# A change to a kernel

A Trainium2 kernel in Tile for eight cores. Each change is traced through the code before it is run; then its result is given, and at the end why.

## The inputs

From the reference program:

~~~python
D_MODEL = 1024
BATCH = 1
SEQ = 512
DEPTH = 1
CONV_DIM = 512
CONV_WIDTH = 3
N_HEADS = 16
N_KV_HEADS = 4
HEAD_DIM = 64
GROUP = N_HEADS // N_KV_HEADS
CMP_LEN = 32
CMP_STRIDE = 16
CMP_HIDDEN = 256
SEL_LEN = 64
SEL_TOP = 16
WINDOW = 512
Q_BLOCK = 64
N_NSA_BRANCHES = 3
D_FF = -(-8 * D_MODEL // (3 * 256)) * 256
EPS = 1e-6
Q_COLS = N_HEADS * HEAD_DIM
KV_COLS = N_KV_HEADS * HEAD_DIM
IN_SIZES = (CONV_DIM, CONV_DIM, CONV_DIM, Q_COLS,
            KV_COLS, KV_COLS, KV_COLS, KV_COLS, KV_COLS, KV_COLS,
            N_NSA_BRANCHES * N_HEADS, D_MODEL, D_MODEL)
IN_COLS = sum(IN_SIZES)
kernel_name = "hybrid_shortconv_nsa_gated_merge"
_drawn_inputs = setup_float32
def setup_float32(seed: int = 0) -> dict:
    key = jax.random.key(0)
    ks = jax.random.split(key, 20)
    L = DEPTH
    nrm = lambda k, shape, fan_in: jax.random.normal(k, shape, jnp.float32) * (fan_in ** -0.5)
    gain = lambda k, shape: 1.0 + 0.05 * jax.random.normal(k, shape, jnp.float32)
    return {
        "x": jax.random.normal(ks[0], (BATCH, SEQ, D_MODEL), jnp.float32),
        "w_in": nrm(ks[1], (L, D_MODEL, IN_COLS), D_MODEL),
        "conv_w": nrm(ks[2], (L, CONV_WIDTH, CONV_DIM), CONV_WIDTH),
        "w_conv_out": nrm(ks[3], (L, CONV_DIM, D_MODEL), CONV_DIM),
        "cmp_pos_k": 0.1 * jax.random.normal(ks[4], (L, CMP_LEN, HEAD_DIM), jnp.float32),
        "cmp_w1_k": nrm(ks[5], (L, CMP_LEN * HEAD_DIM, CMP_HIDDEN), CMP_LEN * HEAD_DIM),
        "cmp_w2_k": nrm(ks[6], (L, CMP_HIDDEN, HEAD_DIM), CMP_HIDDEN),
        "cmp_pos_v": 0.1 * jax.random.normal(ks[7], (L, CMP_LEN, HEAD_DIM), jnp.float32),
        "cmp_w1_v": nrm(ks[8], (L, CMP_LEN * HEAD_DIM, CMP_HIDDEN), CMP_LEN * HEAD_DIM),
        "cmp_w2_v": nrm(ks[9], (L, CMP_HIDDEN, HEAD_DIM), CMP_HIDDEN),
        "w_attn_out": nrm(ks[10], (L, Q_COLS, D_MODEL), Q_COLS),
        "w_o": nrm(ks[11], (L, D_MODEL, D_MODEL), D_MODEL),
        "g_mix": gain(ks[12], (L, D_MODEL)),
        "g_ffn": gain(ks[13], (L, D_MODEL)),
        "w_gate": nrm(ks[14], (L, D_MODEL, D_FF), D_MODEL),
        "w_up": nrm(ks[15], (L, D_MODEL, D_FF), D_MODEL),
        "w_down": nrm(ks[16], (L, D_FF, D_MODEL), D_FF),
        "g_final": gain(ks[17], (D_MODEL,)),
    }
def setup_float32(seed=0):
    import zlib
    import numpy as np
    out = dict(_drawn_inputs(seed))
    spreads = {}
    factors = {'cmp_pos_k': 32.685, 'cmp_pos_v': 3.527}
    for name, (base, spread) in spreads.items():
        noise = np.random.default_rng([zlib.crc32(name.encode()), seed]).standard_normal(out[name].shape)
        drawn = base * np.exp(spread * noise) if base else spread * noise
        out[name] = __import__('jax').numpy.asarray(drawn.astype(out[name].dtype))
    for name, factor in factors.items():
        out[name] = (out[name] * factor).astype(out[name].dtype)
    return out
def setup_inputs():
    return {k: jnp.asarray(v).astype(jnp.bfloat16) for k, v in setup_float32(0).items()}
~~~

## The kernel

This version passes the check below.

~~~python
from concourse import mybir
import concourse.bass as bass
from concourse.libnrt import PhysicalAddress, get_dma_mask_from_physical, logical_to_physical_core_id
from concourse.masks import make_identity, make_causal_mask
ACT = mybir.ActivationFunctionType
ALU = mybir.AluOpType
AX = mybir.AxisListType
BF = mybir.dt.bfloat16
F32 = mybir.dt.float32
I32 = mybir.dt.int32
ALL8 = ("core_a", "core_b", "hbm")
G8 = [list(range(8))]
EPS = 1e-6
NEG = -1.0e30
def input_shard_spec():
    return {
        "w_gate": (None, None, ALL8),
        "w_up": (None, None, ALL8),
        "w_down": (None, ALL8, None),
    }
def kernel(tc, ins, outs):
    nc = tc.nc
    out = outs[0]
    x = ins["x"]
    win = ins["w_in"]
    PE, DVE, SC, GP, SP = nc.tensor, nc.vector, nc.scalar, nc.gpsimd, nc.sync
    pid = nc.partition_id()
    kvh = pid // 2
    with tc.sbuf_pool(name="cst", bufs=1) as C, tc.sbuf_pool(name="wk", bufs=2) as W, \
            tc.sbuf_pool(name="tiny", bufs=4) as T, \
            tc.psum_pool(name="p2", bufs=2) as P, tc.psum_pool(name="p1", bufs=1) as P1:
        def bank(tag, shape=(128, 512), dt=F32):
            return (P if tag in ("pp", "s", "st") else P1).tile(list(shape), dt, name="b_" + tag, tag=tag)
        gm = C.tile([8, 128], BF, name="gm")
        gf = C.tile([8, 128], BF, name="gf")
        pos = C.tile([32, 128], BF, name="pos")
        xtt = C.tile([128, 4, 1024], BF, name="xtt", tag="xt")
        xt = [xtt[:, t, :] for t in range(4)]
        SP.dma_start(out=xt[0], in_=x[0, 0:128, :])
        SP.dma_start(out=gm[:], in_=ins["g_mix"][0, :].rearrange("(k p) -> k p", p=128))
        for t in range(1, 4):
            SP.dma_start(out=xt[t], in_=x[0, 128 * t:128 * (t + 1), :])
        def wload(dst, start, n):
            SP.dma_start(out=dst, in_=win[0, :, bass.ds(start, n)].rearrange("(k p) f -> p k f", p=128))
        wq = C.tile([128, 8, 128], BF, name="wq", tag="x_a")
        wkk = C.tile([128, 8, 128], BF, name="wkk", tag="x_b")
        wvg = C.tile([128, 8, 134], BF, name="wvg")
        wg48 = C.tile([128, 8, 48], BF, name="wg48")
        wcv = C.tile([128, 8, 128], BF, name="wcv", tag="x_c")
        wcb = C.tile([128, 8, 128], BF, name="wcb", tag="x_d")
        wh = C.tile([128, 8, 64], BF, name="wh")
        wgc = C.tile([128, 8, 128], BF, name="wgc", tag="x_e")
        wga = C.tile([128, 8, 128], BF, name="wga", tag="x_f")
        w1 = [C.tile([128, 16, 256], BF, name=f"w1{n}", tag=f"w1{n}") for n in "kv"]
        w2 = [C.tile([128, 2, 64], BF, name=f"w2{n}") for n in "kv"]
        wload(wkk[:, :, 0:64], 3072 + kvh * 64, 64)
        wload(wkk[:, :, 64:128], 3584 + kvh * 64, 64)
        wload(wq[:], 1536 + pid * 128, 128)
        wload(wcv[:, :, 0:64], 2560 + kvh * 64, 64)
        wload(wcv[:, :, 64:128], 2816 + kvh * 64, 64)
        wload(wvg[:, :, 0:64], 3328 + kvh * 64, 64)
        wload(wvg[:, :, 64:128], 3840 + kvh * 64, 64)
        wload(wg48[:], 4096, 48)
        SP.dma_start(out=gf[:], in_=ins["g_ffn"][0, :].rearrange("(k p) -> k p", p=128))
        SP.dma_start(out=pos[0:16, :], in_=ins["cmp_pos_k"][0].rearrange("(j p) d -> j (p d)", p=2))
        SP.dma_start(out=pos[16:32, :], in_=ins["cmp_pos_v"][0].rearrange("(j p) d -> j (p d)", p=2))
        wload(wh[:], 1024 + pid * 64, 64)
        for i, n in enumerate("kv"):
            SP.dma_start(out=w1[i][:], in_=ins[f"cmp_w1_{n}"][0].rearrange("(j q) f -> q j f", q=128))
            SP.dma_start(out=w2[i][:], in_=ins[f"cmp_w2_{n}"][0].rearrange("(j q) f -> q j f", q=128))
        wload(wcb[:, :, 0:64], 512 + pid * 64, 64)
        wload(wcb[:, :, 64:128], 0 + pid * 64, 64)
        cw = C.tile([64, 3], BF, name="cw")
        with nc.allow_non_contiguous_dma(reason="192 values"):
            SP.dma_start(out=cw[:], in_=ins["conv_w"][0, :, bass.ds(pid * 64, 64)].rearrange("k c -> c k"))
        wload(wgc[:], 4144 + pid * 128, 128)
        wload(wga[:], 5168 + pid * 128, 128)
        wco = C.tile([64, 8, 1024], BF, name="wco")
        SP.dma_start(out=wco[:], in_=ins["w_conv_out"][0].rearrange("(r p) f -> p r f", p=64))
        xo = C.tile([128, 512], BF, name="xo")
        xr = x[0].rearrange("(t s a) f -> t s a f", s=8, a=16)
        for hf in range(2):
            for t in range(4):
                SP.dma_start(out=xo[64 * hf + 16 * t:64 * hf + 16 * t + 16, :],
                             in_=xr[t, bass.ds(pid, 1), :, 512 * hf:512 * hf + 512].rearrange("s a f -> (s a) f"))
        wao = C.tile([128, 8, 1024], BF, name="wao")
        wo = C.tile([128, 8, 1024], BF, name="wo")
        for hf in range(2):
            SP.dma_start(out=wao[:, 4 * hf:4 * hf + 4, :], in_=ins["w_attn_out"][0, 512 * hf:512 * hf + 512, :].rearrange("(r p) f -> p r f", p=128))
        for hf in range(2):
            SP.dma_start(out=wo[:, 4 * hf:4 * hf + 4, :], in_=ins["w_o"][0, 512 * hf:512 * hf + 512, :].rearrange("(r p) f -> p r f", p=128))
        wg = C.tile([128, 8, 352], BF, name="wg")
        wu = C.tile([128, 8, 352], BF, name="wu")
        wd = C.tile([128, 3, 1024], BF, name="wd")
        gfin = C.tile([128, 256], BF, name="gfin")
        idn = C.tile([128, 128], BF, name="idn")
        make_identity(nc, idn[:])
        warm = C.tile([128, 1], F32, name="warm")
        epst = C.tile([128, 1], F32, name="epst")
        DVE.memset(epst[:], EPS)
        SC.activation(warm[:], epst[:], ACT.Sqrt)
        onesf = C.tile([128, 128], F32, name="onesf")
        DVE.memset(onesf[:], 1.0 / 1024)
        cm = C.tile([128, 128], BF, name="cm")
        make_causal_mask(nc, cm[:], mask_val=NEG)
        cmT = C.tile([128, 128], BF, name="cmT")
        GP.memset(cmT[:], 0.0)
        GP.affine_select(out=cmT[:], in_=cmT[:], compare_op=ALU.is_ge, fill=NEG, base=0, pattern=[[1, 128]], channel_multiplier=-1)
        kaug = [C.tile([66, 512], BF, name=f"kaug{b}") for b in range(2)]
        qaug = [C.tile([66, 512], BF, name=f"qaug{h}") for h in range(2)]
        for b in range(2):
            GP.memset(kaug[b][64:66, :], 0.0)
            GP.affine_select(out=kaug[b][64:66, :], in_=kaug[b][64:66, :], compare_op=ALU.not_equal, fill=1.0,
                             base=-b, pattern=[[0, 512]], channel_multiplier=1)
        vaug = C.tile([128, 2, 4, 65], BF, name="vaug")
        GP.memset(vaug[:], 1.0)
        mc = C.tile([128, 4, 32], F32, name="mc")
        GP.memset(mc[:], 0.0)
        GP.affine_select(out=mc[:], in_=mc[:], compare_op=ALU.is_ge, fill=NEG, base=-31, pattern=[[128, 4], [-16, 32]], channel_multiplier=1)
        vcb = C.tile([64, 128], BF, name="vcb")
        GP.memset(vcb[:], 0.0)
        upad = C.tile([64, 514], BF, name="upad")
        GP.memset(upad[:, 0:2], 0.0)
        quad = C.tile([128, 4, 32], F32, name="quad")
        pairf = C.tile([128, 64], F32, name="pairf")
        def periodic(ap, period, value):
            GP.memset(ap, 0.0)
            for o in range(0, 128, period):
                GP.affine_select(out=ap, in_=ap, compare_op=ALU.not_equal, fill=value, base=-o,
                                 pattern=[[0, n] for n in ap.shape[1:-1]] + [[-1, period]], channel_multiplier=1)
        gmT = C.tile([128, 8], F32, name="gmT")
        gfT = C.tile([128, 8], F32, name="gfT")
        posT = C.tile([128, 32], BF, name="posT")
        nT = C.tile([128, 8, 512], BF, name="nT", tag="big0")
        oT = C.tile([128, 8, 64], BF, name="oT")
        bcv = C.tile([64, 8, 64], BF, name="bcv")
        Gc = C.tile([128, 8, 64], BF, name="Gc")
        Ga = C.tile([128, 8, 64], BF, name="Ga")
        oA = C.tile([128, 8, 64], BF, name="oA")
        bA = C.tile([64, 8, 64], BF, name="bA")
        GcA = C.tile([128, 8, 64], BF, name="GcA")
        GaA = C.tile([128, 8, 64], BF, name="GaA")
        perm = lambda ap: ap.rearrange("p (t s a) -> p t s a", t=4, s=8)
        own = lambda ap: ap.rearrange("p s (t a) -> p t s a", t=4)
        with tc.manual_schedule(engines={mybir.EngineType.PE, mybir.EngineType.DVE, mybir.EngineType.Activation}):
            dum = bank("o")
            def spin(n):
                for _ in range(n):
                    PE.matmul(dum[:, 0:128], lhsT=idn[:], rhs=idn[:], start=True, stop=True)
            spin(14)
            ss = C.tile([128, 4], F32, name="ss")
            pg = bank("m", (128, 64), BF)
            for t in range(4):
                jk = W.tile([128, 1024], BF, name="jk", bufs=1)
                SC.activation(jk[:], xt[t], ACT.Square, accum_out=ss[:, t:t + 1])
                pt = bank("pp" if t % 2 else "s", (128, 8, 128), BF)
                for k in range(8):
                    PE.transpose(pt[:, k, :], xt[t][:, 128 * k:128 * k + 128], idn[:])
                if t == 0:
                    PE.transpose(pg[:, 0:8], gm[:], idn[0:8, 0:8])
                    DVE.tensor_copy(gmT[:], pg[:, 0:8])
                cut = 5 if t == 3 else 8
                DVE.tensor_tensor(nT[:, 0:cut, 128 * t:128 * t + 128], pt[:, 0:cut], gmT[:, 0:cut].unsqueeze(2).to_broadcast([128, cut, 128]), op=ALU.mult)
                for k in range(cut, 8):
                    SC.activation(nT[:, k, 128 * t:128 * t + 128], pt[:, k, :], ACT.Copy, scale=gmT[:, k:k + 1])
                spin(3)
            rv = C.tile([128, 4], F32, name="rv")
            rh = C.tile([128, 4], F32, name="rh")
            SC.activation(rv[:], ss[:], ACT.Sqrt, scale=1.0 / 1024, bias=epst[:])
            DVE.reciprocal(rv[:], rv[:])
            DVE.tensor_scalar(rh[:], rv[:], 0.5, None, op0=ALU.mult)
            SC.activation(warm[:], rh[:, 0:1], ACT.Exp)
            dg = C.tile([128, 4, 128], F32, name="dg", tag="f0")
            for t in range(4):
                DVE.tensor_scalar(dg[:, t], idn[:], rv[:, t:t + 1], 1024.0, op0=ALU.mult, op1=ALU.mult)
            def proj(w, m):
                ps = bank("pp")
                for k in range(8):
                    PE.matmul(ps[0:m, :], lhsT=w[:, k, :], rhs=nT[:, k, :], start=(k == 0), stop=(k == 7))
                return ps
            def mul(out, a, b):
                DVE.tensor_tensor(out, a, b, op=ALU.mult)
            R = C.tile([128, 512], F32, name="R")
            pkk = proj(wkk, 128)
            pR = bank("o")
            for t in range(4):
                PE.matmul(pR[:, 128 * t:128 * t + 128], lhsT=onesf[:], rhs=dg[:, t], start=True, stop=True)
            SC.copy(R[:], pR[:])
            mul(kaug[0][0:64, :], pkk[0:64, :], R[0:64, :])
            mul(kaug[1][0:64, :], pkk[64:128, :], R[64:128, :])
            pq = proj(wq, 128)
            mul(qaug[0][0:64, :], pq[0:64, :], R[0:64, :])
            mul(qaug[1][0:64, :], pq[64:128, :], R[64:128, :])
            periodic(quad[:], 32, 1.0 / 1024)
            periodic(pairf[:], 64, 1.0)
            msum = C.tile([128, 2, 32], BF, name="msum")
            GP.memset(msum[:], 0.0)
            for t in range(2):
                for r in range(8):
                    GP.affine_select(out=msum[:, t, 16 * t:16 * t + 16], in_=msum[:, t, 16 * t:16 * t + 16], compare_op=ALU.not_equal, fill=1.0,
                                     base=-16 * r, pattern=[[-1, 16]], channel_multiplier=1)
            R2 = C.tile([64, 512], F32, name="R2")
            GP.tensor_tensor(R2[:], R[0:64, :], R[0:64, :], op=ALU.mult)
            blk = [C.tile([128, 16, 32], BF, name=f"blk{n}") for n in "kv"]
            gat = C.tile([128, 4, 6], F32, name="gat")
            negm = [C.tile([128, 4, 2], BF, name=f"negm{h}") for h in range(2)]
            osum = C.tile([128, 4, 128], F32, name="osum")
            osb = C.tile([128, 4, 128], BF, name="osb")
            obc = C.tile([128, 4, 2, 64], F32, name="obc")
            kcm = C.tile([64, 32], BF, name="kcm")
            ge = C.tile([128, 4, 32], BF, name="ge")
            z = C.tile([128, 4, 32], F32, name="z")
            pce = C.tile([128, 4, 2, 32], BF, name="pce")
            ic = C.tile([128, 4, 2], F32, name="ic")
            def stage_cv():
                ps = bank("pp")
                for k in range(8):
                    PE.matmul(ps[:], lhsT=wcv[:, k, :], rhs=nT[:, k, :], start=(k == 0), stop=(k == 7))
                    yield
                cvt = C.tile([128, 512], BF, name="cvt")
                mul(cvt[:], ps[:], R[:])
                for i in range(2):
                    src = cvt[64 * i:64 * i + 64, :]
                    for p in range(2):
                        for jj in range(2):
                            ap = src[:, 16 * jj:16 * jj + 496].rearrange("d (n j p) -> d j n p", j=8, p=2)[:, :, :, p]
                            GP.tensor_copy(blk[i][64 * p:64 * p + 64, 8 * jj:8 * jj + 8, 0:31], ap)
            def stage_v():
                DVE.tensor_copy(wvg[:, :, 128:134].rearrange("p k (b h) -> p k b h", h=2),
                                wg48[:].rearrange("p k (b h) -> p k b h", h=16)[:, :, :, bass.ds(2 * pid, 2)])
                for t2 in range(2):
                    pv = bank("m", (128, 2, 134))
                    for t in range(2):
                        for k in range(8):
                            tt = 2 * t2 + t
                            PE.matmul(pv[:, t, :], lhsT=nT[:, k, 128 * tt:128 * tt + 128], rhs=wvg[:, k, :], start=(k == 0), stop=(k == 7))
                            if k % 4 == 3:
                                yield
                    for t in range(2):
                        tt = 2 * t2 + t
                        SC.activation(vaug[:, :, tt, 0:64], pv[:, t, 0:128].rearrange("p (b d) -> p b d", b=2), ACT.Copy, scale=rv[:, tt:tt + 1])
                        SC.activation(gat[:, tt, :], pv[:, t, 128:134], ACT.Tanh, scale=rh[:, tt:tt + 1])
                DVE.tensor_scalar(gat[:], gat[:], 0.5, 0.5, op0=ALU.mult, op1=ALU.add)
            hs = C.tile([64, 512], BF, name="hs")
            bs = C.tile([64, 512], BF, name="bs")
            u0 = C.tile([64, 512], F32, name="u0")
            def stage_h():
                ph = bank("pp")
                for k in range(8):
                    PE.matmul(ph[0:64, :], lhsT=wh[:, k, :], rhs=nT[:, k, :], start=(k == 0), stop=(k == 7))
                    yield
                SC.copy(hs[:], ph[0:64, :])
            def stage_conv():
                pc = bank("pp")
                for k in range(8):
                    PE.matmul(pc[:], lhsT=wcb[:, k, :], rhs=nT[:, k, :], start=(k == 0), stop=(k == 7))
                    yield
                cwf = C.tile([64, 3], F32, name="cwf")
                GP.tensor_copy(cwf[:], cw[:])
                mul(u0[:], pc[0:64, :], hs[:])
                mul(bs[:], pc[64:128, :], R[64:128, :])
                GP.tensor_tensor(upad[:, 2:514], u0[:], R2[:], op=ALU.mult)
                cv = C.tile([64, 512], F32, name="cv")
                DVE.tensor_scalar(cv[:], upad[:, 0:512], cwf[:, 0:1], None, op0=ALU.mult)
                DVE.scalar_tensor_tensor(u0[:], in0=upad[:, 1:513], scalar=cwf[:, 1:2], in1=cv[:], op0=ALU.mult, op1=ALU.add)
                DVE.scalar_tensor_tensor(cv[:], in0=upad[:, 2:514], scalar=cwf[:, 2:3], in1=u0[:], op0=ALU.mult, op1=ALU.add)
                GP.tensor_tensor(own(bcv[:]), perm(cv[:]), perm(bs[:]), op=ALU.mult)
            def stage_gate(w, dst, eng):
                ps = bank("pp")
                for k in range(8):
                    PE.matmul(ps[:], lhsT=w[:, k, :], rhs=nT[:, k, :], start=(k == 0), stop=(k == 7))
                    yield
                tg = W.tile([128, 512], F32, name="tg")
                mul(tg[:], ps[:], R[:])
                SC.activation(tg[:], tg[:], ACT.Tanh, scale=0.5)
                eng.tensor_scalar(own(dst[:]), perm(tg[:]), 0.5, 0.5, op0=ALU.mult, op1=ALU.add)
            def stage_pos():
                pg2 = bank("m", (128, 64), BF)
                PE.transpose(pg2[:, 0:8], gf[:], idn[0:8, 0:8])
                PE.transpose(pg2[:, 32:64], pos[:], idn[0:32, 0:32])
                DVE.tensor_copy(gfT[:], pg2[:, 0:8])
                DVE.tensor_copy(posT[:], pg2[:, 32:64])
                for i in range(2):
                    GP.tensor_copy(blk[i][:, :, 31:32], posT[:, 16 * i:16 * i + 16].unsqueeze(2))
                yield
            def stage_hid(i):
                pc = bank("m", (128, 2, 32))
                for hc in range(2):
                    for j in range(16):
                        PE.matmul(pc[:, hc, :], lhsT=w1[i][:, j, 128 * hc:128 * hc + 128], rhs=blk[i][:, j, :], start=(j == 0), stop=(j == 15))
                        if j % 8 == 7:
                            yield
                pcb = T.tile([128, 2], F32, name="pcb")
                DVE.tensor_copy(pcb[:], pc[:, :, 31])
                DVE.tensor_tensor(z[:, 2 * i:2 * i + 2, :], pc[:], pcb[:].unsqueeze(2).to_broadcast([128, 2, 32]), op=ALU.add)
            def stage_gelu():
                z2 = C.tile([128, 4, 32], F32, name="z2")
                mul(z2[:], z[:], z[:])
                DVE.tensor_scalar(z2[:], z2[:], 0.044715, 1.0, op0=ALU.mult, op1=ALU.add)
                mul(z2[:], z2[:], z[:])
                th = C.tile([128, 4, 32], F32, name="th")
                SC.activation(th[:], z2[:], ACT.Tanh, scale=0.7978845608028654)
                DVE.scalar_tensor_tensor(ge[:], in0=th[:], scalar=1.0, in1=z[:], op0=ALU.add, op1=ALU.mult)
                ge2 = C.tile([128, 2, 2, 32], BF, name="ge2")
                for d in range(2):
                    GP.tensor_copy(ge2[:, :, d, :], ge[:, 2:4, :])
                yield
                yield
                yield
                pk = bank("m", (64, 128))
                for hc in range(2):
                    PE.matmul(pk[:, 0:32], lhsT=w2[0][:, hc, :], rhs=ge[:, hc, :], start=(hc == 0), stop=(hc == 1))
                for hc in range(2):
                    PE.matmul(pk[:, 64:128], lhsT=ge2[:, hc, :, :].rearrange("p a b -> p (a b)"), rhs=w2[1][:, hc, :], start=(hc == 0), stop=(hc == 1))
                DVE.tensor_scalar(kcm[:], pk[:, 0:32], 0.5, None, op0=ALU.mult)
                SC.activation(vcb[0:32, 0:64], pk[0:32, 64:128], ACT.Copy, scale=0.5)
                SC.activation(vcb[32:64, 64:128], pk[32:64, 64:128], ACT.Copy, scale=0.5)
            def stage_cscore():
                sc = bank("m", (128, 4, 2, 32))
                for t in range(4):
                    for h in range(2):
                        PE.matmul(sc[:, t, h, :], lhsT=qaug[h][0:64, 128 * t:128 * t + 128], rhs=kcm[:], start=True, stop=True)
                sm = C.tile([128, 4, 2, 32], F32, name="sm")
                DVE.tensor_tensor(sm[:], sc[:], mc[:].unsqueeze(2).to_broadcast([128, 4, 2, 32]), op=ALU.add)
                mx = C.tile([128, 4, 2], F32, name="mxc")
                DVE.tensor_reduce(mx[:], sm[:], axis=AX.X, op=ALU.max)
                DVE.tensor_scalar(mx[:], mx[:], -1.0e20, None, op0=ALU.max)
                DVE.tensor_tensor(sm[:], sm[:], mx[:].unsqueeze(3).to_broadcast([128, 4, 2, 32]), op=ALU.subtract)
                SC.activation(pce[:], sm[:], ACT.Exp, scale=0.125)
                dc = C.tile([128, 4, 2], F32, name="dc")
                DVE.tensor_reduce(dc[:], pce[:], axis=AX.X, op=ALU.add)
                DVE.tensor_scalar(ic[:], dc[:], 1e-30, None, op0=ALU.max)
                DVE.reciprocal(ic[:], ic[:])
                mul(ic[:], ic[:], gat[:, :, 0:2])
                yield
            def stage_cout():
                pct = bank("m", (64, 512), BF)
                for t in range(4):
                    PE.transpose(pct[:, 128 * t:128 * t + 128], pce[:, t].rearrange("p h n -> p (h n)"), idn[:])
                pcs = C.tile([64, 512], BF, name="pcs")
                SC.copy(pcs[:], pct[:])
                yield
                yield
                yield
                oc = bank("m", (128, 4, 2, 64))
                for t in range(4):
                    PE.matmul(oc[:, t].rearrange("p h d -> p (h d)"), lhsT=pcs[:, 128 * t:128 * t + 128], rhs=vcb[:], start=True, stop=True)
                mul(obc[:], oc[:], ic[:].unsqueeze(3).to_broadcast([128, 4, 2, 64]))
                yield
            def both(a, b):
                a, b = iter(a), iter(b)
                live = [a, b]
                while live:
                    for g in list(live):
                        try:
                            next(g)
                        except StopIteration:
                            live.remove(g)
                            continue
                        yield
            def chain(*gs):
                for g in gs:
                    yield from g
            work = chain(stage_cv(), stage_v(), stage_pos(), stage_h(), stage_hid(0), stage_hid(1),
                         both(stage_conv(), chain(stage_gelu(), stage_cscore())),
                         both(stage_gate(wgc, Gc, GP), stage_cout()))
            def fill(n):
                for _ in range(n):
                    next(work, None)
            def row_max(h, nf):
                mt = T.tile([128, 4, 2], F32, name="mt")
                for t in range(4):
                    n = 128 * (t + 1)
                    nb = 2 if t < 2 else 1
                    for b0 in range(0, 2, nb):
                        s = bank("s", (128, nb, 512 // nb))
                        for bi in range(nb):
                            PE.matmul(s[:, bi, 0:n], lhsT=qaug[h][0:64, n - 128:n], rhs=kaug[b0 + bi][0:64, 0:n], start=True, stop=False)
                            PE.matmul(s[:, bi, n - 128:n], lhsT=idn[:], rhs=cm[:], start=False, stop=True)
                        DVE.tensor_reduce(mt[:, t, b0:b0 + nb], s[:, :, 0:n], axis=AX.X, op=ALU.max)
                        fill(nf)
                DVE.tensor_scalar(negm[h][:], mt[:], -1.0, None, op0=ALU.mult)
            def put_max(h):
                nm = bank("m", (66, 512), BF)
                for t in range(4):
                    PE.transpose(nm[64:66, 128 * t:128 * t + 128], negm[h][:, t, :], idn[:])
                SC.copy(qaug[h][64:66, :], nm[64:66, :])
            def scores(h, b, fills):
                pts = []
                for j in range(4):
                    st = bank("st")
                    n = 512 - 128 * j
                    PE.matmul(st[:, 0:n], lhsT=kaug[b][:, 128 * j:128 * j + 128], rhs=qaug[h][:, 128 * j:512], start=True, stop=False)
                    PE.matmul(st[:, 0:128], lhsT=idn[:], rhs=cmT[:], start=False, stop=True)
                    pt = W.tile([128, 512], BF, name=f"pt{j}")
                    SC.activation(pt[:, 0:n], st[:, 0:n], ACT.Exp, scale=0.125)
                    pts.append(pt)
                    fill(fills[j])
                return pts
            def weigh(h, b, pts):
                o = bank("o", (128, 4, 65))
                for t in range(4):
                    for j in range(t + 1):
                        PE.matmul(o[:, t, :], lhsT=pts[j][:, 128 * (t - j):128 * (t - j) + 128], rhs=vaug[:, b, j, :], start=(j == 0), stop=(j == t))
                ir = T.tile([128, 4], F32, name="ir")
                DVE.tensor_scalar(ir[:], o[:, :, 64], 1e-30, None, op0=ALU.max)
                DVE.reciprocal(ir[:], ir[:])
                mul(ir[:], ir[:], gat[:, :, 2 * (b + 1) + h])
                irb = ir[:].unsqueeze(2).to_broadcast([128, 4, 64])
                hsl = slice(64 * h, 64 * h + 64)
                if b == 0:
                    mul(osum[:, :, hsl], o[:, :, 0:64], irb)
                else:
                    GP.tensor_tensor(osum[:, :, hsl], osum[:, :, hsl], obc[:, :, h, :], op=ALU.add)
                    ob = W.tile([128, 4, 64], F32, name="ob")
                    mul(ob[:], o[:, :, 0:64], irb)
                    DVE.tensor_tensor(osb[:, :, hsl], osum[:, :, hsl], ob[:], op=ALU.add)
            fill(4)
            row_max(0, 1)
            row_max(1, 2)
            put_max(0)
            p00 = scores(0, 0, (1, 3, 2, 2))
            p01 = scores(0, 1, (1, 3, 2, 2))
            put_max(1)
            weigh(0, 0, p00)
            p10 = scores(1, 0, (1, 3, 2, 2))
            weigh(1, 0, p10)
            p11 = scores(1, 1, (1, 3, 2, 2))
            fill(100)
            weigh(0, 1, p01)
            weigh(1, 1, p11)
            work = stage_gate(wga, Ga, DVE)
            fill(8)
            pot = bank("m", (128, 512), BF)
            for t in range(4):
                PE.transpose(pot[:, 128 * t:128 * t + 128], osb[:, t, :], idn[:])
            DVE.tensor_copy(own(oT[:]), perm(pot[:]))
            fill(100)
            with tc.collective(replica_groups=G8, shared_outs=[bA[:], GcA[:], oA[:], GaA[:]], sems=4) as cc:
                pairs = ((bA, bcv), (GcA, Gc), (oA, oT), (GaA, Ga))
                inc = [cc.remote_dma_broadcast_einops(d[:], s[:], remote_sem=cc.sems[i], rearrange="R p S f -> S p R f")
                       for i, (d, s) in enumerate(pairs)]
                for i, (d, s) in enumerate(pairs):
                    cc.wait_inc(cc.sems[i], inc[i], acquire=[d[:]])
            DVE.tensor_copy(wg[0:1, 0, 0:1], oT[0:1, 0, 0:1])
            SP.dma_start(out=wg[:], in_=ins["w_gate"][0].rearrange("(k p) f -> p k f", p=128))
            SP.dma_start(out=wu[:], in_=ins["w_up"][0].rearrange("(k p) f -> p k f", p=128))
            SP.dma_start(out=wd[:, 0:2, :], in_=ins["w_down"][0, 0:256, :].rearrange("(k p) f -> p k f", p=128))
            SP.dma_start(out=wd[0:96, 2, :], in_=ins["w_down"][0, 256:352, :])
            for fq in range(4):
                SP.dma_start(out=gfin[32 * fq:32 * fq + 32, :], in_=ins["g_final"][256 * fq:256 * fq + 256].partition_broadcast(32))
            xoT = C.tile([128, 2, 4, 64], BF, name="xoT")
            pxo = bank("pp", (128, 4, 2, 64), BF)
            for c in range(4):
                PE.transpose(pxo[:, c].rearrange("p h i -> p (h i)"), xo[:, 128 * c:128 * c + 128], idn[:])
            DVE.tensor_copy(xoT[:].rearrange("p h c i -> p c h i"), pxo[:])
            yc = bank("pp", (128, 8, 64))
            for c in range(8):
                for r in range(8):
                    PE.matmul(yc[:, c, :], lhsT=wco[:, r, 128 * c:128 * c + 128], rhs=bA[:, r, :], start=(r == 0), stop=(r == 7))
            m1 = C.tile([128, 8, 64], F32, name="m1", tag="x_a")
            mul(m1[:], yc[:], GcA[:])
            phT = [bank("st", (128, 4, 64)) for _ in range(2)]
            for hf in range(2):
                PE.matmul(phT[hf][:].rearrange("p c i -> p (c i)"), lhsT=idn[:], rhs=xoT[:, hf].rearrange("p c i -> p (c i)"), start=True, stop=False)
            mix = C.tile([128, 8, 64], BF, name="mix")
            m2 = C.tile([128, 8, 64], F32, name="m2", tag="x_b")
            for ch in range(2):
                ya = bank("s", (128, 4, 64))
                cs = slice(4 * ch, 4 * ch + 4)
                for c in range(4):
                    for r in range(8):
                        col = 128 * (4 * ch + c)
                        PE.matmul(ya[:, c, :], lhsT=wao[:, r, col:col + 128], rhs=oA[:, r, :], start=(r == 0), stop=(r == 7))
                mul(m2[:, cs, :], ya[:], GaA[:, cs, :])
                DVE.tensor_tensor(mix[:, cs, :], m1[:, cs, :], m2[:, cs, :], op=ALU.add)
            for kh, hf in ((0, 0), (0, 1), (1, 0), (1, 1)):
                for c in range(4):
                    for k in range(4 * kh, 4 * kh + 4):
                        col = 512 * hf + 128 * c
                        PE.matmul(phT[hf][:, c, :], lhsT=wo[:, k, col:col + 128], rhs=mix[:, k, :], start=False, stop=(k == 7 and c == 3))
            gh = [C.tile([128, 4, 64], BF, name=f"gh{i}") for i in range(2)]
            N2 = [C.tile([128, 4, 8, 64], BF, name=f"N2{i}", tag="w1" + "kv"[i]) for i in range(2)]
            rr = C.tile([128, 64], F32, name="rr")
            RR = C.tile([128, 8, 64], F32, name="RR", tag="x_c")
            for hf in range(2):
                mul(gh[hf][:], phT[hf][:], gfT[:, 4 * hf:4 * hf + 4].unsqueeze(2).to_broadcast([128, 4, 64]))
            ph = bank("pp")
            for k in range(8):
                for hf in range(2):
                    PE.matmul(ph[64 * hf:64 * hf + 64, :], lhsT=mix[:, k, :], rhs=wo[:, k, 512 * hf:512 * hf + 512], start=(k == 0), stop=(k == 7))
            h32 = C.tile([128, 512], F32, name="h32", tag="x_d")
            DVE.tensor_tensor(h32[:], ph[:], xo[:], op=ALU.add)
            jk2 = C.tile([128, 512], BF, name="jk2")
            ssh = C.tile([128, 1], F32, name="ssh")
            SC.activation(jk2[:], h32[:], ACT.Square, accum_out=ssh[:])
            SC.activation(warm[:], ssh[:], ACT.Sqrt)
            dsq = C.tile([128, 64], F32, name="dsq")
            DVE.tensor_scalar(dsq[:], pairf[:], ssh[:], None, op0=ALU.mult)
            hb = C.tile([128, 512], BF, name="hb")
            SC.copy(hb[:], h32[:])
            hlo = C.tile([128, 512], BF, name="hlo")
            GP.tensor_tensor(hlo[:], h32[:], hb[:], op=ALU.subtract)
            act = C.tile([128, 3, 512], BF, name="act")
            Dtt = C.tile([128, 2, 2, 1024], BF, name="Dtt", tag="xt")
            RS = [C.tile([128, 2, 1024], BF, name=f"RS{i}") for i in range(2)]
            FA = C.tile([128, 2, 8, 256], BF, name="FA", tag="big0")
            FO = [C.tile([128, 256], BF, name=f"FO{i}") for i in range(2)]
            GP.memset(FA[:], 0.0)
            gps = [bank("pp"), bank("pp"), bank("s"), bank("s"), bank("st"), bank("st")]
            ms = (128, 128, 96)
            def gate_up(kh, j, g):
                w = wu if g else wg
                for k in range(4):
                    PE.matmul(gps[2 * j + g][0:ms[j], :], lhsT=w[:, 4 * kh + k, 128 * j:128 * j + ms[j]],
                              rhs=N2[kh][:, k].rearrange("p r i -> p (r i)"), start=(kh == 0 and k == 0), stop=(kh == 1 and k == 3))
            with tc.collective(replica_groups=G8, shared_outs=[N2[0][:], N2[1][:], RR[:]], sems=3) as cc:
                i0 = [cc.remote_dma_broadcast_einops(N2[hf][:], gh[hf][:], remote_sem=cc.sems[hf], repeat="R p c f -> S p c R f")
                      for hf in range(2)]
                for hf in range(2):
                    cc.wait_inc(cc.sems[hf], i0[hf], acquire=[N2[hf][:]])
                gate_up(0, 0, 0)
                gate_up(0, 0, 1)
                pss = bank("m", (128, 64))
                PE.matmul(pss[:], lhsT=onesf[:], rhs=dsq[:], start=True, stop=True)
                SC.activation(rr[:], pss[:], ACT.Sqrt, bias=epst[:])
                DVE.reciprocal(rr[:], rr[:])
                SC.activation(warm[:], rr[:, 0:1], ACT.Silu)
                i2 = cc.remote_dma_broadcast_einops(RR[:], rr[:], remote_sem=cc.sems[2], repeat="R p f -> S p R f")
                cc.wait_inc(cc.sems[2], i2, acquire=[RR[:]])
            for j, g in ((1, 0), (1, 1), (2, 0), (2, 1)):
                gate_up(0, j, g)
            psf = [bank("m", (128, 256)), bank("o", (128, 256))]
            for p in range(2):
                for i, src in enumerate((hb, hlo)):
                    for fq in range(4):
                        c0 = 64 * (fq // 2) + 32 * p
                        PE.matmul(psf[p][32 * fq:32 * fq + 32, :], lhsT=idn[:, c0:c0 + 32], rhs=src[:, 256 * (fq % 2):256 * (fq % 2) + 256],
                                  start=(i == 0), stop=False)
            pr = lambda ap: ap.rearrange("p (s t a) -> p s t a", s=8, t=4)
            for j in range(3):
                m = ms[j]
                gate_up(1, j, 0)
                sg = W.tile([128, 512], F32, name="sg")
                sr = W.tile([128, 512], F32, name="sr")
                RRf = RR[0:m].rearrange("p r i -> p (r i)")
                mul(sg[0:m, :], gps[2 * j][0:m, :], RRf)
                SC.activation(sr[0:m, :], sg[0:m, :], ACT.Silu)
                mul(sg[0:m, :], sr[0:m, :], RRf)
                gate_up(1, j, 1)
                mul(act[0:m, j, :].rearrange("p (t s a) -> p s t a", t=4, s=8), pr(sg[0:m, :]), pr(gps[2 * j + 1][0:m, :]))
            tags = ["pp", "pp", "s", "s", "st", "st", "pp", "pp"]
            for p in range(2):
                grp = [(t, hf, bank(tags[4 * p + 2 * t + hf])) for t in range(2) for hf in range(2)]
                for js in ((0, 1), (2,)):
                    for t, hf, pd in grp:
                        for j in js:
                            tt = 2 * p + t
                            PE.matmul(pd[:], lhsT=act[0:ms[j], j, 128 * tt:128 * tt + 128], rhs=wd[0:ms[j], j, 512 * hf:512 * hf + 512], start=(j == 0), stop=(j == 2))
                for t, hf, pd in grp:
                    (SC.copy if hf else DVE.tensor_copy)(Dtt[:, p, t, 512 * hf:512 * hf + 512], pd[:])
            SC.activation(warm[:], Dtt[:, 1, 1, 1023:1024], ACT.Square)
            SC.activation(warm[:], epst[:], ACT.Sqrt)
            orr = out[0].rearrange("(t r a) f -> t a r f", t=4, r=8)
            def finish(p):
                for t in range(2):
                    for fq in range(4):
                        PE.matmul(psf[p][32 * fq:32 * fq + 32, :], lhsT=msum[:, t, :], rhs=RS[p][:, t, 256 * fq:256 * fq + 256], start=False, stop=(t == 1))
                ssf = T.tile([128, 1], F32, name="ssf")
                SC.activation(jk2[:, 0:256], psf[p][:], ACT.Square, accum_out=ssf[:])
                psr = bank("st", (128, 1))
                PE.matmul(psr[:], lhsT=quad[:].rearrange("p c i -> p (c i)"), rhs=ssf[:], start=True, stop=True)
                rf = T.tile([128, 1], F32, name="rf")
                SC.activation(rf[:], psr[:], ACT.Sqrt, bias=epst[:])
                DVE.reciprocal(rf[:], rf[:])
                DVE.scalar_tensor_tensor(FO[p][:], in0=psf[p][:], scalar=rf[:], in1=gfin[:], op0=ALU.mult, op1=ALU.mult)
            with tc.collective(replica_groups=G8, shared_outs=[RS[0][:], RS[1][:], FA[:]], sems=4) as cc:
                i0 = [cc.remote_dma_broadcast_einops(RS[p][:], Dtt[:, p], remote_sem=cc.sems[p], rearrange="R (S a) t f -> S (R a) t f")
                      for p in range(2)]
                for p in range(2):
                    cc.wait_inc(cc.sems[p], i0[p], acquire=[RS[p][:]])
                for p in range(2):
                    finish(p)
                    for arm in tc.SwitchCoreId([mybir.EngineType.Pool]):
                        me = arm.logical % 8
                        phys = [logical_to_physical_core_id(arm.logical - me + r, arm.node_id_4 & 1, trn_type="TRN2") for r in range(8)]
                        masks = [get_dma_mask_from_physical(c, phys[0]) for c in phys]
                        pa = PhysicalAddress.from_phys(phys[0])
                        cc.remote_dma(FA[:, p, me, :], FO[p][:], remote_sem=cc.sems[2 + p], pid=pa.pnc, routing_id=pa.rid, dma_engine_mask=masks[me])
                        if me == 0:
                            cc.wait_inc(cc.sems[2 + p], sum(bin(m).count("1") for m in masks), acquire=[FA[:, p]])
            for p in range(2):
                for t in range(2):
                    for fq in range(4):
                        p0 = 32 * fq + 16 * t
                        eng = SP if fq % 2 else SC
                        eng.dma_start(out=orr[2 * p + t, :, :, 256 * fq:256 * fq + 256], in_=FA[p0:p0 + 16, p, :, :])
~~~

## The check

Each version is built for the chip and then run in the instruction-level simulator with its race detector on. The run must end, and the outputs must be finite and agree with the reference within bounds. A version can fail by a data race, a semaphore race, a deadlock, NaN or inf, wrong values, a read of memory that it has not written, or a refusal by the build. The simulator fills memory that was never written with NaN and refuses most reads of bytes that still belong to an earlier tile. Tile gives a tile its slot at its first write; tiles of one tag take their slots in the order in which the code first writes them, while other ready work may be reordered; a deadlock over slots is found when the kernel is built.

## Change 1, to the kernel above

~~~diff
--- before.py
+++ after.py
@@ -36,9 +36,8 @@
         pos = C.tile([32, 128], BF, name="pos")
         xtt = C.tile([128, 4, 1024], BF, name="xtt", tag="xt")
         xt = [xtt[:, t, :] for t in range(4)]
-        SP.dma_start(out=xt[0], in_=x[0, 0:128, :])
         SP.dma_start(out=gm[:], in_=ins["g_mix"][0, :].rearrange("(k p) -> k p", p=128))
-        for t in range(1, 4):
+        for t in range(4):
             SP.dma_start(out=xt[t], in_=x[0, 128 * t:128 * (t + 1), :])
         def wload(dst, start, n):
             SP.dma_start(out=dst, in_=win[0, :, bass.ds(start, n)].rearrange("(k p) f -> p k f", p=128))
@@ -101,6 +100,8 @@
         SC.activation(warm[:], epst[:], ACT.Sqrt)
         onesf = C.tile([128, 128], F32, name="onesf")
         DVE.memset(onesf[:], 1.0 / 1024)
+        one1 = C.tile([1, 1], F32, name="one1")
+        DVE.memset(one1[:], 1.0)
         cm = C.tile([128, 128], BF, name="cm")
         make_causal_mask(nc, cm[:], mask_val=NEG)
         cmT = C.tile([128, 128], BF, name="cmT")
@@ -147,23 +148,22 @@
             def spin(n):
                 for _ in range(n):
                     PE.matmul(dum[:, 0:128], lhsT=idn[:], rhs=idn[:], start=True, stop=True)
-            spin(14)
+            spin(8)
             ss = C.tile([128, 4], F32, name="ss")
             pg = bank("m", (128, 64), BF)
+            PE.transpose(pg[:, 0:8], gm[:], idn[0:8, 0:8])
+            DVE.tensor_copy(gmT[:], pg[:, 0:8])
             for t in range(4):
                 jk = W.tile([128, 1024], BF, name="jk", bufs=1)
                 SC.activation(jk[:], xt[t], ACT.Square, accum_out=ss[:, t:t + 1])
                 pt = bank("pp" if t % 2 else "s", (128, 8, 128), BF)
                 for k in range(8):
                     PE.transpose(pt[:, k, :], xt[t][:, 128 * k:128 * k + 128], idn[:])
-                if t == 0:
-                    PE.transpose(pg[:, 0:8], gm[:], idn[0:8, 0:8])
-                    DVE.tensor_copy(gmT[:], pg[:, 0:8])
                 cut = 5 if t == 3 else 8
                 DVE.tensor_tensor(nT[:, 0:cut, 128 * t:128 * t + 128], pt[:, 0:cut], gmT[:, 0:cut].unsqueeze(2).to_broadcast([128, cut, 128]), op=ALU.mult)
                 for k in range(cut, 8):
                     SC.activation(nT[:, k, 128 * t:128 * t + 128], pt[:, k, :], ACT.Copy, scale=gmT[:, k:k + 1])
-                spin(3)
+                spin(3 if t < 3 else 12)
             rv = C.tile([128, 4], F32, name="rv")
             rh = C.tile([128, 4], F32, name="rh")
             SC.activation(rv[:], ss[:], ACT.Sqrt, scale=1.0 / 1024, bias=epst[:])
@@ -181,16 +181,21 @@
             def mul(out, a, b):
                 DVE.tensor_tensor(out, a, b, op=ALU.mult)
             R = C.tile([128, 512], F32, name="R")
-            pkk = proj(wkk, 128)
+            pkk = bank("pp")
             pR = bank("o")
-            for t in range(4):
-                PE.matmul(pR[:, 128 * t:128 * t + 128], lhsT=onesf[:], rhs=dg[:, t], start=True, stop=True)
+            for k in range(8):
+                PE.matmul(pkk[:], lhsT=wkk[:, k, :], rhs=nT[:, k, :], start=(k == 0), stop=(k == 7))
+                if k == 4:
+                    for t in range(4):
+                        PE.matmul(pR[:, 128 * t:128 * t + 128], lhsT=onesf[:], rhs=dg[:, t], start=True, stop=True)
             SC.copy(R[:], pR[:])
             mul(kaug[0][0:64, :], pkk[0:64, :], R[0:64, :])
             mul(kaug[1][0:64, :], pkk[64:128, :], R[64:128, :])
             pq = proj(wq, 128)
             mul(qaug[0][0:64, :], pq[0:64, :], R[0:64, :])
             mul(qaug[1][0:64, :], pq[64:128, :], R[64:128, :])
+            DVE.tensor_copy(wvg[:, :, 128:134].rearrange("p k (b h) -> p k b h", h=2),
+                            wg48[:].rearrange("p k (b h) -> p k b h", h=16)[:, :, :, bass.ds(2 * pid, 2)])
             periodic(quad[:], 32, 1.0 / 1024)
             periodic(pairf[:], 64, 1.0)
             msum = C.tile([128, 2, 32], BF, name="msum")
@@ -224,10 +229,8 @@
                     for p in range(2):
                         for jj in range(2):
                             ap = src[:, 16 * jj:16 * jj + 496].rearrange("d (n j p) -> d j n p", j=8, p=2)[:, :, :, p]
-                            GP.tensor_copy(blk[i][64 * p:64 * p + 64, 8 * jj:8 * jj + 8, 0:31], ap)
+                            (SC.copy if jj and i == 0 else GP.tensor_copy)(blk[i][64 * p:64 * p + 64, 8 * jj:8 * jj + 8, 0:31], ap)
             def stage_v():
-                DVE.tensor_copy(wvg[:, :, 128:134].rearrange("p k (b h) -> p k b h", h=2),
-                                wg48[:].rearrange("p k (b h) -> p k b h", h=16)[:, :, :, bass.ds(2 * pid, 2)])
                 for t2 in range(2):
                     pv = bank("m", (128, 2, 134))
                     for t in range(2):
@@ -367,7 +370,7 @@
             def fill(n):
                 for _ in range(n):
                     next(work, None)
-            def row_max(h, nf):
+            def row_max(h, nf, hook=None):
                 mt = T.tile([128, 4, 2], F32, name="mt")
                 for t in range(4):
                     n = 128 * (t + 1)
@@ -379,9 +382,11 @@
                             PE.matmul(s[:, bi, n - 128:n], lhsT=idn[:], rhs=cm[:], start=False, stop=True)
                         DVE.tensor_reduce(mt[:, t, b0:b0 + nb], s[:, :, 0:n], axis=AX.X, op=ALU.max)
                         fill(nf)
+                    if t == 1 and hook:
+                        hook()
                 DVE.tensor_scalar(negm[h][:], mt[:], -1.0, None, op0=ALU.mult)
             def put_max(h):
-                nm = bank("m", (66, 512), BF)
+                nm = bank("o", (66, 512), BF)
                 for t in range(4):
                     PE.transpose(nm[64:66, 128 * t:128 * t + 128], negm[h][:, t, :], idn[:])
                 SC.copy(qaug[h][64:66, :], nm[64:66, :])
@@ -415,19 +420,18 @@
                     ob = W.tile([128, 4, 64], F32, name="ob")
                     mul(ob[:], o[:, :, 0:64], irb)
                     DVE.tensor_tensor(osb[:, :, hsl], osum[:, :, hsl], ob[:], op=ALU.add)
-            fill(4)
+            fill(8)
             row_max(0, 1)
-            row_max(1, 2)
-            put_max(0)
+            row_max(1, 2, lambda: put_max(0))
             p00 = scores(0, 0, (1, 3, 2, 2))
+            put_max(1)
             p01 = scores(0, 1, (1, 3, 2, 2))
-            put_max(1)
             weigh(0, 0, p00)
             p10 = scores(1, 0, (1, 3, 2, 2))
+            weigh(0, 1, p01)
+            p11 = scores(1, 1, (1, 3, 2, 2))
             weigh(1, 0, p10)
-            p11 = scores(1, 1, (1, 3, 2, 2))
             fill(100)
-            weigh(0, 1, p01)
             weigh(1, 1, p11)
             work = stage_gate(wga, Ga, DVE)
             fill(8)
@@ -530,6 +534,13 @@
                 cc.wait_inc(cc.sems[2], i2, acquire=[RR[:]])
             for j, g in ((1, 0), (1, 1), (2, 0), (2, 1)):
                 gate_up(0, j, g)
+            rrow = C.tile([1, 512], F32, name="rrow")
+            GP.tensor_copy(rrow[:].rearrange("p (t r a) -> p t r a", t=4, r=8), RR[0:1].rearrange("p r (t a) -> p t r a", t=4))
+            prt = bank("m", (128, 4))
+            for t in range(4):
+                PE.matmul(prt[:, t:t + 1], lhsT=rrow[:, 128 * t:128 * t + 128], rhs=one1[:], start=True, stop=True)
+            rtok = C.tile([128, 4], F32, name="rtok")
+            DVE.tensor_copy(rtok[:], prt[:])
             psf = [bank("m", (128, 256)), bank("o", (128, 256))]
             for p in range(2):
                 for i, src in enumerate((hb, hlo)):
@@ -542,11 +553,9 @@
                 m = ms[j]
                 gate_up(1, j, 0)
                 sg = W.tile([128, 512], F32, name="sg")
-                sr = W.tile([128, 512], F32, name="sr")
                 RRf = RR[0:m].rearrange("p r i -> p (r i)")
                 mul(sg[0:m, :], gps[2 * j][0:m, :], RRf)
-                SC.activation(sr[0:m, :], sg[0:m, :], ACT.Silu)
-                mul(sg[0:m, :], sr[0:m, :], RRf)
+                SC.activation(sg[0:m, :], sg[0:m, :], ACT.Silu)
                 gate_up(1, j, 1)
                 mul(act[0:m, j, :].rearrange("p (t s a) -> p s t a", t=4, s=8), pr(sg[0:m, :]), pr(gps[2 * j + 1][0:m, :]))
             tags = ["pp", "pp", "s", "s", "st", "st", "pp", "pp"]
@@ -558,7 +567,11 @@
                             tt = 2 * p + t
                             PE.matmul(pd[:], lhsT=act[0:ms[j], j, 128 * tt:128 * tt + 128], rhs=wd[0:ms[j], j, 512 * hf:512 * hf + 512], start=(j == 0), stop=(j == 2))
                 for t, hf, pd in grp:
-                    (SC.copy if hf else DVE.tensor_copy)(Dtt[:, p, t, 512 * hf:512 * hf + 512], pd[:])
+                    dst, sc1 = Dtt[:, p, t, 512 * hf:512 * hf + 512], rtok[:, 2 * p + t:2 * p + t + 1]
+                    if hf:
+                        SC.activation(dst, pd[:], ACT.Copy, scale=sc1)
+                    else:
+                        DVE.tensor_scalar(dst, pd[:], sc1, None, op0=ALU.mult)
             SC.activation(warm[:], Dtt[:, 1, 1, 1023:1024], ACT.Square)
             SC.activation(warm[:], epst[:], ACT.Sqrt)
             orr = out[0].rearrange("(t r a) f -> t a r f", t=4, r=8)
~~~

### Trace

1. Hunks in order.
 - Loads: `xt[0]` moves after `gm`, and the loop becomes `range(4)`.
 - New `one1` [1,1] F32 with a memset.
 - `spin(8)`; the `gm` transpose and `gmT` copy move ahead of the t loop; the last spin becomes 12. Bank `m` (`pg`), bank `o` (`dum`).
 - `pkk` is inlined with the four `pR` matmuls placed after k=4; banks `pp` and `o`.
 - The `wvg[:, :, 128:134]` copy moves from `stage_v` to just after `qaug`.
 - Two of the eight `blk` copies move to ScalarE.
 - `row_max` gains a hook after t=1; `put_max` takes its bank from `o` instead of `m`.
 - `fill(4)` becomes `fill(8)`; the `put_max`, `scores` and `weigh` calls are reordered; `weigh(0, 1)` now precedes `fill(100)`.
 - New `rrow`, `prt` (bank `m`) and `rtok`.
 - `sr` goes; Silu runs in place; one multiply by `RRf` goes.
 - The `Dtt` evacuation is scaled by `rtok`.

2. Loads and `gmT`. All four `xt` slices are still loaded. `PE.transpose(pg[:, 0:8], gm[:], idn[0:8, 0:8])` reads `gm` after its DMA, and `DVE.tensor_copy(gmT[:], pg[:, 0:8])` stands before the first `nT` multiply. `gmT` has its writer first.

3. The `o` bank at the start. `dum` is written last by the spin of 12 and has no reader; `pR` is first written afterwards, also by PE. At k=4 of `pkk`, does the `pR` group disturb the `pkk` accumulation? `pkk` is tag `pp` and `pR` is tag `o`, so these are two banks; the PSUM page of the Trainium skill limits what a starting matmul clears to the bank of its output. The sum over k=5..7 continues undisturbed. `dg` is written by DVE before this point and needs `rv`, which needs only `ss`, so no cycle arises.

4. `wvg` columns 128:134. The new place is before any `fill`, so before the first `pv` matmul of `stage_v`. `wg48` is loaded by SP earlier in the text. The write precedes the read.

5. `blk` copies on ScalarE: i=0, jj=1, p=0 and 1. Sources are `cvt` SBUF, destinations SBUF BF16, start partitions 0 and 64; all are legal for ScalarE. Column 31 is still written by `stage_pos` before `stage_hid`. All 32 columns have writers.

6. `put_max` in bank `o`. The tile order on `o` is `dum`, `pR`, nm(0), nm(1), then the `weigh` tiles. nm(0) is emitted inside `row_max(1, ...)` after t=1; it reads `negm[0]`, whose write `DVE.tensor_scalar(negm[h][:], ...)` ended `row_max(0, 1)`. nm(1) comes after the whole of `row_max(1)`. Each nm is read by `SC.copy(qaug[h][64:66, :], ...)`, emitted at once. `scores(0, 0)` follows `put_max(0)`, and `scores(1, 0)` follows `put_max(1)`. The slots of `o` turn over in the written order without a cycle.

7. Slots of `pt{j}` (two per tag). p00 and p01 fill both. `weigh(0, 0, p00)` precedes p10, which takes p00's slot. `weigh(0, 1, p01)` precedes p11, which takes p01's slot. No slot waits on a later instruction.

8. What does `weigh(0, 1)` read that `fill(100)` used to guarantee? With b=1 it issues `GP.tensor_tensor(osum[:, :, hsl], osum[:, :, hsl], obc[:, :, h, :], op=ALU.add)`. `osum[:, :, 0:64]` was written by `weigh(0, 0)`. `obc` has one writer: `mul(obc[:], oc[:], ic[:]...)` in `stage_cout`, a generator advanced only by `fill`. The yields must therefore be counted.
 - `stage_cv`: 8.
 - `stage_v`: 2 × 2 × 2 (k=3, 7) = 8, total 16.
 - `stage_pos`: 1, total 17.
 - `stage_h`: 8, total 25.
 - `stage_hid` twice: 2 × 2 (j=7, 15) = 4 each, total 33.
 - `both(stage_conv(), chain(stage_gelu(), stage_cscore()))`: 8 + 3 + 1 = 12, total 45. `both` yields once per successful inner step and none on a StopIteration.
 - The last `both(stage_gate, stage_cout)`: alternating, starting with the gate. Step 46 is gate 1, 47 cout 1 (transposes and `pcs`), 48 gate 2, 49 cout 2, 50 gate 3, 51 cout 3, 52 gate 4, 53 cout 4.
 `stage_cout` has three yields after `SC.copy(pcs[:], pct[:])` and then the `oc` matmuls and the `obc` multiply before its fourth. So `obc` is emitted during step 53.

9. Steps consumed before `weigh(0, 1, p01)` in the new order.
 - `fill(8)`: 8.
 - `row_max(0, 1)`: t=0 and t=1 have nb=2, one call each; t=2 and t=3 have nb=1, two calls each; 6 calls × 1 = 6, total 14.
 - `row_max(1, 2)`: 6 × 2 = 12, total 26. The hook consumes none.
 - `scores(0, 0)`: 1+3+2+2 = 8, total 34.
 - `scores(0, 1)`: 42.
 - `scores(1, 0)`: 50.
 `put_max` and `weigh` consume none. At `weigh(0, 1)` the generator stands at step 50, three short of 53. The read of `obc` is emitted with no write before it in the program.

10. Can a dependency repair the order? The read comes first in the traced program, so the only relation between it and the later `mul(obc[:], ...)` is write-after-read: the write is held until the read is done. GpSimd lies outside the manual engines, but reordering would still have to respect that relation. `obc` is a lone tile of pool `C` with no other writer, no memset, and no earlier write. The GpSimd add therefore takes bytes that were never written; how a builder treats a tile read before its first write is not in the printed lines. If the run goes on, the add carries NaN to `osum`, `osb`, `oT` and the output.

11. Other operands of the early `weigh` calls. `gat` is finished on step 17, before step 42 where `weigh(0, 0)` stands. `ic` is written in `stage_cscore`, inside the first 45 steps. `weigh(1, 1)` follows `fill(100)`, so its `obc` half is written. Only the h=0 half is read early.

12. The FFN hunks. `rrow` is ordered (t, r, a) from `RR[0:1]`, giving token 128t+16r+a; each `prt` column is a K=1 product with `one1`, written earlier. `act` is stored (t, s, a), so `rtok[:, 2p+t]` matches the rows of `pd`. Silu sees g·R, and the remaining factor R of the up branch is linear through `w_down`, so scaling `Dtt` is equivalent. `prt` on tag `m` follows `pss`, read by the Sqrt, and precedes `psf[0]`; `rtok` reads it at once. This part holds.

13. Weighing. The one fault is the read of `obc` at step 50 against its write at step 53. It is fixed by the program text, on every core and every schedule. The forecast is a read of memory never written, met at the GpSimd add in `weigh(0, 1)`; a NaN report or a build refusal of the same read are the lesser alternatives.

Verdict before the run: it reads memory that it has not written, or goes out of bounds (chance of passing: 4 in 100).

### Result

The version read memory that it had not written, or went out of bounds.

~~~text
concourse.bass_interp.WorkerFailure: Worker process crashed during simulation: 1 (exit code 1), 2 (exit code 1), 3 (exit code 1), 4 (exit code 1), 5 (exit code 1), 6 (exit code 1), 7 (exit code 1), 8 (exit code 1)
Worker 1 raised RuntimeError: Attempt to read data for sbuf tensor obc_448 (id: 79) accessed memory that's uninitialized
(The other workers' errors are in this exception's `raised`, and on stderr.)
~~~

## Trying a fix

Steps 8 and 9 found this fault: `obc_448` in the message is the tile `obc`, read by `weigh(0, 1, p01)` at generator step 50, while its write is emitted at step 53. The repair has to advance `work` three steps before that read.

~~~diff
--- before.py
+++ after.py
@@ -429,4 +429,5 @@
             weigh(0, 0, p00)
             p10 = scores(1, 0, (1, 3, 2, 2))
+            fill(3)
             weigh(0, 1, p01)
             p11 = scores(1, 1, (1, 3, 2, 2))
~~~

`fill(3)` runs steps 51 to 53, so `oc` and the `obc` multiply are traced before the GpSimd add, which then waits for that write. `pct` and `oc` use bank `m`, the waiting `weigh` tile uses `o`, and the gate matmuls use `pp`, so no slot cycle appears. The margin of the count is zero, and the later FFN scaling has not yet been run; both weigh slightly against it. Chance of passing: 90 in 100.

The patched version passed the check.

The run confirms that three more steps put the write of `obc` ahead of the read; the patched version was not run on a chip. The patch cures the fault. It moves steps 51 to 53 ahead of `weigh(0, 1, p01)` from inside `scores(1, 1, ...)`, and the steps after them come earlier within `scores(1, 1, ...)`. Raising `fill(8)` before `row_max(0, 1)` by three is another place, untested. The other hunks passed together; none was tested alone.

## Why change 1 failed

The deciding rule is program order in the code: a later write cannot feed an earlier read. The ban on reading unwritten bytes is the checker's, shown by the message. Before the change, `fill(100)` stood before `weigh(0, 1, p01)`, so the generator was drained first.

A chip would be harmed too (not run): the add would take leftover SBUF bytes, and the real compressed-branch result for head 0 would be lost.

The trace in hindsight. The forecast was right, by the true cause. Steps 8 and 9 decided it, and their counts hold.

One side remark is false. Step 3 says `dg` "needs `rv`, which needs only `ss`"; `rv` also reads `epst` through `bias=epst[:]`, and `dg` also reads `idn`. Both are written earlier, so its conclusion stands.

Step 10 left open how a read before the first write is treated. The message settles it: the build let it through, and the simulator refused the read. The patched version passed, so no second fault was hidden from this check.

To carry over. When a consumer moves ahead of the call that drains a generator of interleaved work, count the yields up to the write it needs and the steps spent before its new place.
